# A change to a kernel

A Trainium2 kernel in Tile. Each change is traced through the code before it is run; then its result is given, and at the end why.

## The inputs

From the reference program:

~~~python
D_MODEL = 2048
BATCH = 1
SEQ = 512
DEPTH = 1
CHUNK = 64
Q_BLOCK = 128
D_SSM = D_MODEL // 2
SSD_HEADDIM = 64
SSD_HEADS = D_SSM // SSD_HEADDIM
SSD_GROUPS = 2
SSD_STATE = 128
SSD_CONV = 4
SSD_CONV_DIM = D_SSM + 2 * SSD_GROUPS * SSD_STATE
MLA_V = 128
MLA_HEADS = (D_MODEL - D_SSM) // MLA_V
MLA_NOPE = 128
MLA_ROPE = 64
MLA_Q_RANK = 512
MLA_KV_RANK = 256
ROPE_THETA = 10000.0
D_IN_PROJ = D_SSM + SSD_CONV_DIM + SSD_HEADS + MLA_Q_RANK + MLA_KV_RANK + MLA_ROPE
D_FF = 5632
FFN_CONV = 3
PLE_DIM = 256
NORM_EPS = 1e-6
kernel_name = "hybrid_ssd_mla_convffn_ple_block"
~~~

The reference program's inputs, by name, type and shape:

~~~text
x: float32 [1, 512, 2048]
p: float32 [1, 1, 512, 256]
positions: int32 [1, 512]
mix_norm_w: float32 [1, 2048]
w_in: float32 [1, 2048, 3408]
conv_w: float32 [1, 4, 1536]
conv_b: float32 [1, 1536]
dt_bias: float32 [1, 16]
a_log: float32 [1, 16]
d_skip: float32 [1, 16]
ssd_norm_w: float32 [1, 1024]
q_a_norm_w: float32 [1, 512]
w_q_b: float32 [1, 512, 1536]
kv_a_norm_w: float32 [1, 256]
w_kv_b: float32 [1, 256, 2048]
w_out: float32 [1, 2048, 2048]
ffn_norm_w: float32 [1, 2048]
w_ffn_up: float32 [1, 2048, 11264]
ffn_conv_w: float32 [1, 3, 11264]
ffn_conv_b: float32 [1, 11264]
w_ffn_down: float32 [1, 5632, 2048]
ple_norm_w: float32 [1, 2048]
w_ple_gate: float32 [1, 2048, 2048]
b_ple_gate: float32 [1, 2048]
w_ple_proj: float32 [1, 256, 2048]
ple_post_norm_w: float32 [1, 2048]
final_norm_w: float32 [2048]
~~~

## The kernel

This version passes the check below.

~~~python
import math
from contextlib import ExitStack
import concourse.bass as bass
import concourse.tile as tile
from concourse import mybir
from concourse._compat import with_exitstack
F32 = mybir.dt.float32
F32R = mybir.dt.float32r
I32 = mybir.dt.int32
AF = mybir.ActivationFunctionType
ALU = mybir.AluOpType
AX = mybir.AxisListType
P = 128
S = 512
NT = S // P
DM = 2048
KT = DM // P
D_SSM = 1024
NH = 16
HD = 64
CH = 64
NST = 128
QR = 512
KVR = 256
MH = 8
NOPE = 128
ROPE = 64
VD = 128
DFF = 5632
PLE = 256
EPS = 1e-6
SCALE = 1.0 / math.sqrt(NOPE + ROPE)
BIG = 3.0e38
PI = 3.1415925
RND = 12582912.0
INV710 = 0.0014084508238220826
D710 = 6.0288706728107443e-05
INV2PI = 0.15915494309189535
C2A = 6.28125
C2B = 0.0019350051879882812
C2C = 3.019915981956753e-07
_LAYOUT = [
    ("ident", 128), ("mixg", 16), ("ones", 128), ("mhalf", 4),
    ("strict", 128), ("tri", 128), ("minmask", 128), ("freq", 1), ("sgn", 1),
    ("ffng", 16), ("pleg", 16), ("qag", 4), ("kvag", 2), ("ssdg", 8),
    ("convw", 48), ("convb", 12), ("dskip", 8), ("dtb", 1), ("alog", 1),
    ("fcw", 264), ("fcb", 88),
]
_OFF = {}
_o = 0
for _n, _w in _LAYOUT:
    _OFF[_n] = (_o, _w)
    _o += _w
NCONST = _o
NEARLY = 128 + 16 + 128 + 4
@with_exitstack
def block_kernel(ctx, tc, ins, out, dbg=None, stop=None):
    nc = tc.nc
    PS = bass.MemoryType.PSUM
    x, p, positions, consts = ins["x"], ins["p"], ins["positions"], ins["consts"]
    w_in, w_q_b, w_kv_b, w_out = ins["w_in"], ins["w_q_b"], ins["w_kv_b"], ins["w_out"]
    w_up, w_down = ins["w_ffn_up"], ins["w_ffn_down"]
    w_gate, w_proj = ins["w_ple_gate"], ins["w_ple_proj"]
    cpool = ctx.enter_context(tc.tile_pool(name="cpool", bufs=1))
    small = ctx.enter_context(tc.tile_pool(name="small", bufs=1))
    wpool = ctx.enter_context(tc.tile_pool(name="wpool", bufs=1))
    spool = ctx.enter_context(tc.tile_pool(name="spool", bufs=64))
    dpool = ctx.enter_context(tc.tile_pool(name="dpool", bufs=1, space=bass.MemoryType.DRAM))
    psum = ctx.enter_context(tc.tile_pool(name="psum", bufs=8, space=PS))
    cnt = [0]
    def nm(s):
        cnt[0] += 1
        return f"{s}_{cnt[0]}"
    def slot(name, dt=F32):
        return spool.tile([P, 512], dt, tag="s", name=nm(name))
    def bank(name):
        return psum.tile([P, 512], F32, tag="ps", name=nm(name))
    def tiny(name, w=4, bufs=6):
        return small.tile([P, w], F32, tag=f"t{w}_{bufs}", name=nm(name), bufs=bufs)
    def D(name, ap):
        if dbg is not None:
            dbg(nc, name, ap)
    cst = cpool.tile([P, NCONST], F32, name="cst")
    nc.scalar.dma_start(cst[:, :NEARLY], consts[:, :NEARLY])
    def C(name, a=0, b=None):
        o, w = _OFF[name]
        return cst[:, o + a:o + (w if b is None else b)]
    ident = C("ident")
    ones = C("ones")
    onesr = cpool.tile([P, P], F32R, name="onesr")
    nc.vector.tensor_copy(onesr, ones)
    def shaped(t, shape):
        if len(shape) == 2:
            return t[:, :shape[0] * shape[1]].rearrange("p (a b) -> p a b", a=shape[0])
        return t[:, :shape[0]]
    def wload(src, shape):
        raw = wpool.tile([P, 1024], F32, tag="raw", name=nm("raw"), bufs=3)
        v = shaped(raw, shape)
        nc.sync.dma_start(v, src)
        return v
    def wparts(shape):
        hi = wpool.tile([P, 1024], F32R, tag="hi", name=nm("whi"), bufs=3)
        lo = wpool.tile([P, 1024], F32R, tag="lo", name=nm("wlo"), bufs=3)
        return shaped(hi, shape), shaped(lo, shape)
    def wsplit(src, shape):
        raw = wload(src, shape)
        hi, lo = wparts(shape)
        nc.scalar.copy(hi, raw)
        nc.vector.tensor_tensor(lo, raw, hi.bitcast(F32), ALU.subtract)
        return hi, lo
    def wunit(w, k0, nk, c0, ncol):
        return wsplit(w[k0 * P:(k0 + nk) * P, c0:c0 + ncol].rearrange("(k p) c -> p k c", p=P),
                      (nk, ncol))
    class Stream:
        def __init__(self, specs):
            self.specs, self.i = specs, 0
            self.nxt = wunit(*specs[0])
        def get(self):
            cur = self.nxt
            self.i += 1
            self.nxt = wunit(*self.specs[self.i]) if self.i < len(self.specs) else None
            return cur
    def acc3(ps, a, b, first, last):
        nc.tensor.matmul(ps, a[0], b[0], start=first, stop=False)
        nc.tensor.matmul(ps, a[0], b[1], start=False, stop=False)
        nc.tensor.matmul(ps, a[1], b[0], start=False, stop=last)
    def cols(w, k, m):
        return w[0][:, k, m * P:(m + 1) * P], w[1][:, k, m * P:(m + 1) * P]
    def split(src, name, new=None):
        hi = (new or slot)(name + "h", F32R)
        lo = (new or slot)(name + "l", F32R)
        nc.scalar.copy(hi, src)
        nc.vector.tensor_tensor(lo, src, hi.bitcast(F32), ALU.subtract)
        return hi, lo
    def split_gain(src, g, name):
        hi = slot(name + "h", F32R)
        lo = slot(name + "l", F32R)
        nc.scalar.activation(hi, src, AF.Copy, scale=g)
        nc.vector.scalar_tensor_tensor(lo, src, g, hi.bitcast(F32), ALU.mult, ALU.subtract)
        return hi, lo
    class SumSq:
        def __init__(self, name):
            self.name, self.n, self.acc = name, 0, None
        def add(self, src):
            sq = slot(self.name + "sq")
            nc.scalar.activation(sq, src, AF.Square)
            if self.n == 0:
                self.acc = sq
            else:
                nc.gpsimd.tensor_tensor(self.acc, self.acc, sq, ALU.add)
            self.n += 1
        def tok(self, dim):
            ps = bank(self.name + "ss")
            for t in range(NT):
                nc.tensor.matmul(ps[:, t:t + 1], self.acc[:, t * P:(t + 1) * P], ones[:, 0:1],
                                 start=True, stop=True)
            ms = tiny("ms")
            nc.vector.tensor_scalar(ms, ps[:, :NT], 1.0 / dim, EPS, ALU.mult, ALU.add)
            self.rt = tiny("rt")
            nc.gpsimd.tensor_tensor(self.rt, ms, C("mhalf"), ALU.pow)
            return self.rt
        def diag(self):
            hi = small.tile([P, NT], F32R, tag="rth", name=nm("rth"), bufs=2)
            lo = tiny("rtl")
            nc.vector.tensor_copy(hi, self.rt)
            nc.vector.tensor_tensor(lo, self.rt, hi.bitcast(F32), ALU.subtract)
            self.dg = []
            for v in (hi.bitcast(F32), lo):
                d = slot("dg", F32R)
                nc.vector.tensor_tensor(d.rearrange("p (t q) -> p t q", t=NT),
                                        ident.unsqueeze(1).to_broadcast([P, NT, P]),
                                        v.unsqueeze(2).to_broadcast([P, NT, P]), ALU.mult)
                self.dg.append(d)
        def bcast(self):
            pb = bank(self.name + "bc")
            for i in range(2):
                nc.tensor.matmul(pb, onesr, self.dg[i], start=i == 0, stop=i == 1)
            rb = slot(self.name + "rb")
            nc.scalar.copy(rb, pb)
            return rb
    def drive(main, filler):
        debt = 0.0
        for wait in main:
            debt += wait
            while debt > 0.0 and filler is not None:
                d = next(filler, None)
                if d is None:
                    filler = None
                else:
                    debt -= d
    xd = dpool.tile([KT, P, S], F32, name="xd")
    ph1 = ctx.enter_context(ExitStack())
    ext = ph1.enter_context(tc.tile_pool(name="ext1", bufs=1))
    def eslot(name, dt=F32):
        return ext.tile([P, 512], dt, tag="e", name=nm(name), bufs=8)
    xg = []
    n0 = SumSq("n0")
    idle = slot("idle", mybir.dt.bfloat16)
    nc.vector.memset(idle, 0.0)
    nc.scalar.activation(slot("idle")[:, :8], idle[:, :8], AF.Copy, scale=0.0)
    pwarm = bank("warm")
    for _ in range(8):
        nc.tensor.matmul(pwarm, idle[:, :P], idle, start=True, stop=True)
    psA = [bank(f"pa{m}") for m in range(7)]
    wA = []
    xr = [None]
    def prep_x(kt):
        if kt == 0:
            xr[0] = shaped(wpool.tile([P, 1024], F32, tag="raw", name=nm("raw"), bufs=3), (NT, 256))
            for i in range(2):
                nc.sync.dma_start(xr[0][:, :, i * P:(i + 1) * P],
                                  x[:, i * P:(i + 1) * P].rearrange("(t p) f -> p t f", p=P))
        elif kt % 2 == 0:
            xr[0] = wload(x[:, kt * P:(kt + 2) * P].rearrange("(t p) f -> p t f", p=P), (NT, 256))
        pt = bank("xt")
        for t in range(NT):
            nc.tensor.transpose(pt[:, t * P:(t + 1) * P], xr[0][:, t, (kt % 2) * P:(kt % 2 + 1) * P], ident)
        xg.append(split_gain(pt, C("mixg", kt, kt + 1), "xg"))
        xt = slot("xt")
        nc.vector.tensor_copy(xt, pt)
        nc.gpsimd.dma_start(xd[kt], xt)
        n0.add(xt)
    def prep_w(kt):
        raw = wload(w_in[kt * P:(kt + 1) * P, 2560:3408], (848,))
        hi, lo = wparts((848,))
        for a, b, o in (((0, 256, 16), (256, 832, 16)) if kt == 0 else ((0, 832, 16),)) + ((832, 848, -832),):
            nc.scalar.copy(hi[:, a:b], raw[:, a + o:b + o])
            nc.vector.tensor_tensor(lo[:, a:b], raw[:, a + o:b + o], hi[:, a:b].bitcast(F32), ALU.subtract)
        wA.append((hi, lo))
    lead = 3
    nx = nw = 0
    for kt in range(KT):
        while nx < min(KT, kt + 1 + min(lead, kt + 1)):
            prep_x(nx)
            nx += 1
        while nw < min(KT, kt + 2):
            prep_w(nw)
            nw += 1
        if kt == 3:
            nc.sync.dma_start(cst[:, NEARLY:], consts[:, NEARLY:])
        if kt == KT - 1:
            n0.tok(DM)
            n0.diag()
        hi, lo = wA[kt]
        for m in range(7):
            if kt == KT - 1 and m == 5:
                rb0 = n0.bcast()
            c0, c1 = m * P, min(848, (m + 1) * P)
            acc3(psA[m][:c1 - c0], (hi[:, c0:c1], lo[:, c0:c1]), xg[kt], kt == 0, kt == KT - 1)
    order = [4, 5, 0, 1, 2, 3] + [-4, -3, -2, -1]
    st = Stream([(w_in, u * 4, 4, 1024 + g * 256, 256) for g in order for u in range(4)])
    nq, nk = SumSq("nq"), SumSq("nk")
    qa, kva = [], []
    for m in range(6):
        t = slot("qa")
        nc.vector.tensor_tensor(t, psA[m], rb0, ALU.mult)
        (qa if m < 4 else kva).append(t)
        (nq if m < 4 else nk).add(t)
    kd = slot("kd")
    nc.vector.tensor_tensor(kd[:80], psA[6][:80], rb0[:80], ALU.mult)
    D("qa", qa[0])
    D("kd", kd[:80])
    def softplus_dt():
        dta = slot("dta")
        nc.gpsimd.memset(dta[:64], 0.0)
        xb = slot("xb")
        nc.vector.tensor_copy(xb[:16], kd[64:80])
        nc.vector.tensor_scalar(xb[:16], xb[:16], C("dtb")[:16], None, ALU.add)
        ax = slot("ax")
        nc.vector.scalar_tensor_tensor(ax[:16], xb[:16], -1.0, xb[:16], ALU.mult, ALU.max)
        ex = slot("ex")
        nc.scalar.activation(ex[:16], ax[:16], AF.Exp, scale=-1.0)
        ea = tiny("ea", 1)
        nc.scalar.activation(ea[:16], C("alog")[:16], AF.Exp)
        den = slot("den")
        nc.vector.tensor_scalar(den[:16], ex[:16], 2.0, None, ALU.add)
        nc.vector.reciprocal(den[:16], den[:16])
        nc.vector.tensor_tensor(ex[:16], ex[:16], den[:16], ALU.mult)
        nc.vector.tensor_tensor(den[:16], ex[:16], ex[:16], ALU.mult)
        pl = ax
        nc.vector.tensor_scalar(pl[:16], den[:16], 1.0 / 17, None, ALU.mult)
        for c in (15, 13, 11, 9, 7, 5, 3):
            nc.vector.scalar_tensor_tensor(pl[:16], pl[:16], 1.0 / c, den[:16], ALU.add, ALU.mult)
        nc.vector.scalar_tensor_tensor(pl[:16], pl[:16], 1.0, ex[:16], ALU.add, ALU.mult)
        nc.vector.tensor_scalar(xb[:16], xb[:16], 0.0, None, ALU.max)
        nc.vector.scalar_tensor_tensor(dta[:16], pl[:16], 2.0, xb[:16], ALU.mult, ALU.add)
        nc.vector.tensor_scalar(dta[32:48], dta[:16], ea[:16], -1.0, ALU.mult, ALU.mult)
        D("dta", dta[:64])
        return dta
    dta = softplus_dt()
    xs = ext.tile([P, 8, S], F32, tag="big", name="xs", bufs=1)
    bc = {}
    zt = [None] * 8
    conv_done = set()
    def conv_x(j, ps):
        u = slot("u")
        nc.vector.tensor_tensor(u, ps, rb0, ALU.mult)
        o = slot("cv")
        cw = C("convw", j * 4, j * 4 + 4)
        nc.scalar.activation(o, u, AF.Identity, scale=cw[:, 3:4], bias=C("convb", j, j + 1))
        for d in (1, 2, 3):
            nc.vector.scalar_tensor_tensor(o[:, d:], u[:, :S - d], cw[:, 3 - d:4 - d], o[:, d:],
                                           ALU.mult, ALU.add)
        if j < 8:
            dst = xs[:, j]
        else:
            dst = slot("bc")
            bc[j - 8] = dst
        nc.scalar.activation(dst, o, AF.Silu)
        conv_done.add(j)
    def in_proj_rest():
        for g in order:
            ps = [bank("pd"), bank("pd")]
            for u in range(4):
                w = st.get()
                for m in range(2):
                    for k in range(4):
                        acc3(ps[m], cols(w, k, m), xg[u * 4 + k], u == 0 and k == 0, u == 3 and k == 3)
                if u == 3:
                    for m in range(2):
                        if g >= 0:
                            conv_x(g * 2 + m, ps[m])
                        else:
                            j = (g + 4) * 2 + m
                            zt[j] = slot("z")
                            nc.vector.tensor_tensor(zt[j], ps[m], rb0, ALU.mult)
                yield 5.2
    def rope_tables():
        posi = slot("posi", I32)
        nc.sync.dma_start(posi, positions[0:1, :].to_broadcast([P, S]))
        ang = slot("ang")
        nc.vector.tensor_copy(ang, posi)
        nc.vector.tensor_scalar(ang, ang, C("freq"), None, ALU.mult)
        q1 = slot("q1")
        nc.vector.tensor_scalar(q1, ang, INV710, RND, ALU.mult, ALU.add)
        nc.vector.tensor_scalar(q1, q1, RND, None, ALU.subtract)
        q1h = slot("q1h", F32R)
        nc.vector.tensor_copy(q1h, q1)
        q1l = slot("q1l")
        nc.vector.tensor_tensor(q1l, q1, q1h.bitcast(F32), ALU.subtract)
        nc.vector.scalar_tensor_tensor(ang, q1h.bitcast(F32), -710.0, ang, ALU.mult, ALU.add)
        nc.vector.scalar_tensor_tensor(ang, q1l, -710.0, ang, ALU.mult, ALU.add)
        nc.vector.tensor_scalar(q1, q1, D710, None, ALU.mult)
        q3 = slot("q3")
        nc.vector.tensor_tensor(q3, ang, q1, ALU.add)
        nc.vector.tensor_scalar(q3, q3, INV2PI, RND, ALU.mult, ALU.add)
        nc.vector.tensor_scalar(q3, q3, RND, None, ALU.subtract)
        for cc in (C2A, C2B, C2C):
            nc.vector.scalar_tensor_tensor(ang, q3, -cc, ang, ALU.mult, ALU.add)
        nc.vector.tensor_tensor(ang, ang, q1, ALU.add)
        nc.vector.tensor_scalar(ang, ang, PI, -PI, ALU.min, ALU.max)
        sint, cost = slot("sint"), slot("cost")
        nc.scalar.activation(sint, ang, AF.Sin)
        nc.scalar.activation(cost, ang, AF.Sin, scale=0.5)
        nc.vector.tensor_tensor(cost, cost, cost, ALU.mult)
        nc.vector.tensor_scalar(cost, cost, -2.0, 1.0, ALU.mult, ALU.add)
        nc.vector.tensor_scalar(sint, sint, C("sgn"), None, ALU.mult)
        return sint, cost
    def rotate(dst, src, rows, co, si):
        tmp = slot("rt")
        for b0 in range(0, rows, 64):
            nc.vector.tensor_tensor(tmp[b0:b0 + 32], src[b0 + 32:b0 + 64], si[b0 + 32:b0 + 64], ALU.mult)
            nc.vector.tensor_tensor(tmp[b0 + 32:b0 + 64], src[b0:b0 + 32], si[b0:b0 + 32], ALU.mult)
        nc.vector.tensor_tensor(dst[:rows], src[:rows], co[:rows], ALU.mult)
        nc.vector.tensor_tensor(dst[:rows], dst[:rows], tmp[:rows], ALU.add)
    A = {}
    def mla_prep():
        yield 15.0
        nq.tok(QR)
        A["rk_t"] = nk.tok(KVR)
        yield 5.0
        nq.diag()
        nk.diag()
        yield 3.0
        A["rq"] = nq.bcast()
        A["rk"] = nk.bcast()
        yield 2.0
        sint, cost = rope_tables()
        yield 15.0
        kr = slot("kr")
        rotate(kr, kd, 64, cost, sint)
        nc.vector.tensor_copy(kr[64:128], kr[:64])
        A["kr"] = kr
        A["krh"], A["krl"] = split(kr, "kr")
        D("kr", kr)
        A["cosq"], A["sinq"] = slot("cosq"), slot("sinq")
        nc.vector.tensor_tensor(A["cosq"], cost, A["rq"], ALU.mult)
        nc.vector.tensor_tensor(A["sinq"], sint, A["rq"], ALU.mult)
        yield 7.0
    def mla_split():
        A["kg"] = [split_gain(kva[j], C("kvag", j, j + 1), "kg") for j in range(2)]
        yield 0.0
        A["qg"] = [split_gain(qa[j], C("qag", j, j + 1), "qg") for j in range(4)]
        yield 3.0
    dense = in_proj_rest()
    drive(mla_prep(), dense)
    while not conv_done.issuperset((8, 9, 10, 11, 0, 1, 2, 3)):
        next(dense)
    D("xs", xs[:, 0])
    D("b0", bc[0])
    dtt = small.tile([P, 4, 64], F32, name="dtt")
    cda = small.tile([P, 8, 16], F32, name="cda")
    dtt = small.tile([P, NT, 64], F32, name="dtt")
    cda = small.tile([P, NT, 16], F32, name="cda")
    adh = small.tile([P, NT, 16], F32R, name="adh")
    adl = small.tile([P, NT, 16], F32, name="adl")
    strictr = cpool.tile([P, P], F32R, name="strictr")
    def ssd_setup():
        yield 5.0
        pdt = bank("pdt")
        for q in range(NT):
            nc.tensor.transpose(pdt[:, q * 64:(q + 1) * 64], dta[:64, q * P:(q + 1) * P], ident[:64, :64])
        nc.vector.tensor_copy(dtt, pdt[:, :256].rearrange("p (q c) -> p q c", q=NT))
        nc.vector.tensor_copy(adh, dtt[:, :, 32:48])
        nc.vector.tensor_tensor(adl, dtt[:, :, 32:48], adh.bitcast(F32), ALU.subtract)
        nc.vector.tensor_copy(strictr, C("strict"))
        yield 3.0
        pcd = bank("pcd")
        for q in range(1, NT - 1):
            nc.tensor.matmul(pcd[:, q * 16:(q + 1) * 16], ones, dtt[:, q, 32:48], start=True, stop=True)
        nc.scalar.activation(cda[:, 1:NT - 1], pcd[:, 16:(NT - 1) * 16].rearrange("p (c h) -> p c h", h=16), AF.Exp)
    def h3(t, h=8):
        return t.rearrange("p (h d) -> p h d", h=h)
    def ssd_group(g):
        G = {}
        cb_, cc_ = bc[g], bc[2 + g]
        hst = [None]
        hs = slice(g * 8, g * 8 + 8)
        def seg_a(q):
            cs = slice(q * P, (q + 1) * P)
            v = G[q] = {}
            if q > 0:
                ab = v["ab"] = eslot("ab")
                nc.gpsimd.tensor_copy(h3(ab), dtt[:, q, 32 + g * 8:40 + g * 8].unsqueeze(2).to_broadcast([P, 8, HD]))
            v["rh"] = []
            for hh in range(2):
                for i, part in enumerate((adh.bitcast(F32), adl)):
                    t = eslot("rh", F32R)
                    h0 = g * 8 + hh * 4
                    eng = nc.vector if i == 0 else nc.gpsimd
                    eng.tensor_tensor(h3(t, 4), part[:, q, h0:h0 + 4].unsqueeze(2).to_broadcast([P, 4, P]),
                                      C("tri").unsqueeze(1).to_broadcast([P, 4, P]), ALU.mult)
                    v["rh"].append(t)
            px = bank("px")
            for j in range(4):
                nc.tensor.transpose(px[:, j * P:(j + 1) * P], xs[:, g * 4 + j, cs], ident)
            pb = bank("pb")
            nc.tensor.transpose(pb[:, :P], cb_[:, cs], ident)
            nc.tensor.matmul(pb[:, P:2 * P], cb_[:, cs], cc_[:, cs], start=True, stop=True)
            xdt = v["xdt"] = slot("xdt")
            nc.vector.tensor_tensor(h3(xdt), h3(px), dtt[:, q, hs].unsqueeze(2).to_broadcast([P, 8, HD]), ALU.mult)
            bt = v["bt"] = small.tile([P, P], F32, tag="bt", name=nm("bt"), bufs=2)
            nc.scalar.copy(bt, pb[:, :P])
            cbm = v["cbm"] = small.tile([P, P], F32, tag="cbm", name=nm("cbm"), bufs=2)
            nc.vector.tensor_tensor(cbm, pb[:, P:2 * P], C("tri"), ALU.mult)
        def seg_b(q):
            v = G[q]
            v["el"] = []
            if q < NT - 1:
                xdd = v["xdd"] = slot("xdd")
            for hh in range(2):
                pg = bank("pg")
                for i in range(2):
                    nc.tensor.matmul(pg, strictr, v["rh"][hh * 2 + i], start=i == 0, stop=i == 1)
                el = slot("el")
                nc.scalar.activation(el, pg, AF.Exp)
                if q < NT - 1:
                    hc = slice(hh * 256, hh * 256 + 256)
                    nc.vector.tensor_tensor(h3(xdd[:, hc], 4), h3(v["xdt"][:, hc], 4),
                                            h3(el, 4)[:, :, P - 1:P].to_broadcast([P, 4, HD]), ALU.mult)
                nc.vector.tensor_tensor(h3(el, 4), h3(el, 4), v["cbm"].unsqueeze(1).to_broadcast([P, 4, P]),
                                        ALU.mult)
                v["el"].append(el)
            if q > 0:
                pe = bank("pe")
                for j in range(4):
                    nc.tensor.matmul(pe[:, j * P:(j + 1) * P], v["ab"][:, j * P:(j + 1) * P], C("tri"),
                                     start=True, stop=True)
                ec = v["ec"] = slot("ec")
                nc.scalar.activation(ec, pe, AF.Exp)
        def seg_c(q):
            v = G[q]
            if q > 0:
                po = v["po"] = bank("po")
                for j in range(4):
                    nc.tensor.matmul(po[:, j * P:(j + 1) * P], hst[0][:, j * P:(j + 1) * P],
                                     cc_[:, q * P:(q + 1) * P], start=True, stop=True)
            if q < NT - 1:
                hn = slot("hst")
                if q > 0:
                    nc.vector.tensor_tensor(h3(hn), h3(hst[0]), cda[:, q, hs].unsqueeze(2).to_broadcast([P, 8, HD]),
                                            ALU.mult)
                pst = bank("pst")
                nc.tensor.matmul(pst, v["bt"], v["xdd"], start=True, stop=True)
                if q > 0:
                    nc.vector.tensor_tensor(hn, pst, hn, ALU.add)
                else:
                    nc.scalar.copy(hn, pst)
                hst[0] = hn
            py = v["py"] = bank("py")
            for h in range(8):
                nc.tensor.matmul(py[(h % 2) * 64:(h % 2) * 64 + 64, (h // 2) * P:(h // 2 + 1) * P],
                                 v["xdt"][:, h * HD:(h + 1) * HD], v["el"][h // 4][:, (h % 4) * P:(h % 4 + 1) * P],
                                 start=True, stop=True)
            xv = xs[:, g * 4:g * 4 + 4, q * P:(q + 1) * P]
            nc.gpsimd.tensor_tensor(xv, xv, C("dskip", g * 4, g * 4 + 4).unsqueeze(2).to_broadcast([P, 4, P]),
                                    ALU.mult)
            if q > 0:
                yt = slot("yt")
                nc.vector.tensor_tensor(yt, v["po"], v["ec"], ALU.mult)
                nc.vector.tensor_tensor(yt, py, yt, ALU.add)
                nc.gpsimd.tensor_tensor(xv, xv, h3(yt, 4), ALU.add)
            else:
                nc.vector.tensor_tensor(xv, h3(py, 4), xv, ALU.add)
            del G[q]
        seg_a(0)
        yield 4.0
        seg_b(0)
        yield 3.0
        for q in range(NT):
            if q < NT - 1:
                seg_a(q + 1)
            yield 4.0
            seg_c(q)
            if q < NT - 1:
                yield 1.5
                seg_b(q + 1)
                yield 3.0
    y_parts = {}
    def gate_norm(g):
        ny = SumSq("ny")
        js = range(g * 4, g * 4 + 4)
        for j in js:
            nc.scalar.activation(zt[j], zt[j], AF.Silu)
        for j in js:
            nc.vector.tensor_tensor(zt[j], zt[j], xs[:, j], ALU.mult)
            ny.add(zt[j])
        yield 2.0
        ny.tok(512)
        ny.diag()
        yield 4.0
        rb = ny.bcast()
        for j in js:
            nc.vector.tensor_tensor(zt[j], zt[j], rb, ALU.mult)
            y_parts[j] = split_gain(zt[j], C("ssdg", j, j + 1), "ys")
        yield 4.0
    drive(ssd_setup(), dense)
    for g in range(2):
        while not conv_done.issuperset(range(g * 4, g * 4 + 4)):
            next(dense)
        drive(ssd_group(g), dense)
    while zt[3] is None:
        next(dense)
    drive(gate_norm(0), dense)
    drive(mla_split(), dense)
    for _ in dense:
        pass
    D("y", xs[:, 0])
    D("y7", xs[:, 7])
    rq, rk, rk_t, kg, kr, krh, krl, cosq, sinq, qg = [
        A[n] for n in ("rq", "rk", "rk_t", "kg", "kr", "krh", "krl", "cosq", "sinq", "qg")]
    ym = [None]
    def mla_weights(hp):
        wq = []
        for u in range(2):
            raw = wload(w_q_b[u * 256:(u + 1) * 256, hp * 384:(hp + 1) * 384]
                        .rearrange("(k p) c -> p k c", p=P), (2, 384))
            hi, lo = wparts((2, 384))
            for a, b, w, o in ((0, 256, 128, 0), (256, 384, 64, 128)):
                for k in range(2):
                    rv = raw[:, k].rearrange("p (h c) -> p h c", h=2)[:, :, o:o + w]
                    hv = hi[:, k, a:b].rearrange("p (h c) -> p h c", h=2)
                    lv = lo[:, k, a:b].rearrange("p (h c) -> p h c", h=2)
                    nc.scalar.copy(hv, rv)
                    nc.vector.tensor_tensor(lv, rv, hv.bitcast(F32), ALU.subtract)
            wq.append((hi, lo))
        return wq
    def mla_pair(hp):
        qn, kn, kf, qf, qst = [], [], [], [], []
        wkv = wunit(w_kv_b, 0, 2, hp * 512, 512)
        for m in range(2):
            ps = bank("pk")
            for kt in range(2):
                acc3(ps, cols(wkv, kt, 2 * m), kg[kt], kt == 0, kt == 1)
            t = slot("kf")
            nc.vector.tensor_tensor(t, ps, rk, ALU.mult)
            kf.append(t)
            kn.append(split(t, "kn"))
        wq = mla_weights(hp)
        for m in range(3):
            ps = bank("pq")
            for kt in range(4):
                acc3(ps, cols(wq[kt // 2], kt % 2, m), qg[kt], kt == 0, kt == 3)
            t = slot("qf")
            if m < 2:
                nc.vector.tensor_tensor(t, ps, rq, ALU.mult)
            else:
                rotate(t, ps, 128, cosq, sinq)
            qf.append(t)
            if m < 2:
                qn.append(split(t, "qn"))
                continue
            for i in range(2):
                r, o = slice(i * 64, i * 64 + 64), slice(64 - i * 64, 128 - i * 64)
                st_ = slot("qs", F32R)
                nc.scalar.copy(st_[r], t[r])
                nc.vector.tensor_tensor(st_[o], t[r], st_[r].bitcast(F32), ALU.subtract)
                qst.append(st_)
        wv = [t.rearrange("p k (h c) -> p k h c", h=2)[:, :, :, P:] for t in wkv]
        vh, vl = eslot("vh", F32R), eslot("vl", F32R)
        v2 = eslot("v2", F32R)
        vf = eslot("vf")
        vp = []
        for t in range(NT):
            ps = bank("pv")[:, :256]
            for kt in range(2):
                acc3(ps, (kg[kt][0][:, t * P:(t + 1) * P], kg[kt][1][:, t * P:(t + 1) * P]),
                     (wv[0][:, kt], wv[1][:, kt]), kt == 0, kt == 1)
            rkt = rk_t[:, t:t + 1]
            if t < 3:
                hi, lo = (vh[:, t * 256:(t + 1) * 256], vl[:, t * 256:(t + 1) * 256]) if t < 2 \
                    else (v2[:, :256], v2[:, 256:])
                nc.scalar.activation(hi, ps, AF.Copy, scale=rkt)
                nc.vector.scalar_tensor_tensor(lo, ps, rkt, hi.bitcast(F32), ALU.mult, ALU.subtract)
                vp.append((hi, lo))
            else:
                nc.scalar.activation(vf[:, :256], ps, AF.Copy, scale=rkt)
                vp.append(vf[:, :256])
        if hp == 0:
            D("qn", qf[0])
            D("qr", qf[2])
            D("kn", kf[0])
            D("v3", vp[3])
        yield 5.0
        prob = {}
        def scores(i):
            rr = slice(i * 64, i * 64 + 64)
            for qb in range(NT):
                qs = slice(qb * P, (qb + 1) * P)
                n = (qb + 1) * P
                ps = bank("psc")
                if qb == 0:
                    nc.tensor.matmul(ps[:, :n], qf[i][:, qs], kf[i][:, :n], start=True, stop=False)
                    nc.tensor.matmul(ps[:, :n], qf[2][rr, qs], kr[rr, :n], start=False, stop=True)
                else:
                    acc3(ps[:, :n], (qn[i][0][:, qs], qn[i][1][:, qs]),
                         (kn[i][0][:, :n], kn[i][1][:, :n]), True, False)
                    nc.tensor.matmul(ps[:, :n], qst[i][:, qs], krh[:, :n], start=False, stop=False)
                    nc.tensor.matmul(ps[:, :n], qst[i][rr, qs], krl[rr, :n], start=False, stop=True)
                nc.vector.tensor_tensor(ps[:, qb * P:n], ps[:, qb * P:n], C("minmask"), ALU.min)
                mx = tiny("mx", 1, 8)
                nc.vector.reduce_max(mx, ps[:, :n], AX.X)
                nc.vector.tensor_scalar(mx, mx, -SCALE, None, ALU.mult)
                pr = slot("pr")
                sm = tiny("sm", 1, 8)
                nc.scalar.activation(pr[:, :n], ps[:, :n], AF.Exp, scale=SCALE, bias=mx, accum_out=sm)
                rs = tiny("rs", 1, 8)
                nc.vector.reciprocal(rs, sm)
                nc.vector.tensor_scalar(pr[:, :n], pr[:, :n], rs, None, ALU.mult)
                prob[i, qb] = pr
        pt_parts = {}
        def transposes(i):
            for kb in range(NT):
                pt = bank("pt")
                for qb in range(kb, NT):
                    nc.tensor.transpose(pt[:, qb * P:(qb + 1) * P], prob[i, qb][:, kb * P:(kb + 1) * P], ident)
                cs = slice(kb * P, S)
                if kb < 3:
                    ph, pl = slot("ph", F32R), slot("pl", F32R)
                    nc.scalar.copy(ph[:, cs], pt[:, cs])
                    nc.vector.tensor_tensor(pl[:, cs], pt[:, cs], ph[:, cs].bitcast(F32), ALU.subtract)
                    pt_parts[i, kb] = (ph, pl)
                else:
                    pf = small.tile([P, P], F32, tag="pf", name=nm("pf"), bufs=2)
                    nc.scalar.copy(pf, pt[:, cs])
                    pt_parts[i, kb] = pf
        def values(i):
            pv = bank("po")
            hc = slice(i * P, (i + 1) * P)
            for kb in range(NT):
                cs = slice(kb * P, S)
                pp = pt_parts[i, kb]
                if kb < 3:
                    acc3(pv[:, cs], (vp[kb][0][:, hc], vp[kb][1][:, hc]), (pp[0][:, cs], pp[1][:, cs]),
                         kb == 0, False)
                else:
                    nc.tensor.matmul(pv[:, cs], vp[kb][:, hc], pp, start=False, stop=True)
            j = hp * 2 + i
            if j == 0:
                ym[0] = ext.tile([P, 8, S], F32R, tag="big", name="ymh", bufs=1)
            hi, lo = ym[0][:, j], slot("ymlo", F32R)
            nc.scalar.copy(hi, pv)
            nc.vector.tensor_tensor(lo, pv, hi.bitcast(F32), ALU.subtract)
            y_parts[8 + j] = (hi, lo)
        scores(0)
        yield 5.0
        scores(1)
        yield 2.0
        transposes(0)
        yield 4.0 if hp else 10.0
        values(0)
        transposes(1)
        yield 6.0
        values(1)
    xT = [None] * KT
    def w_out_gen(half, st, done):
        for cu in range(8):
            ps = [bank("pw"), bank("pw")]
            for u in range(2):
                w = st.get()
                for m in range(2):
                    for k in range(4):
                        acc3(ps[m], cols(w, k, m), y_parts[half * 8 + u * 4 + k], u == 0 and k == 0,
                             u == 1 and k == 3)
                if u == 1:
                    for m in range(2):
                        j = cu * 2 + m
                        if xT[j] is None:
                            xT[j] = slot("xT")
                            nc.sync.dma_start(xT[j], xd[j])
                        nc.vector.tensor_tensor(xT[j], ps[m], xT[j], ALU.add)
                        done(j)
                yield 5.2
    def w_out_specs(half):
        return [(w_out, half * 8 + u * 4, 4, cu * 256, 256) for cu in range(8) for u in range(2)]
    pnd = dpool.tile([NT, 4, P, 512], F32, name="pnd")
    prs = small.tile([P, NT], F32, name="prs")
    def proj_gen():
        praw = wload(p.rearrange("(t p) f -> p t f", p=P), (NT, 256))
        pp = []
        for k in range(2):
            pt = bank("ppt")
            for t in range(NT):
                nc.tensor.transpose(pt[:, t * P:(t + 1) * P], praw[:, t, k * P:(k + 1) * P], ident)
            pp.append(split(pt, "pT"))
        yield 1.7
        pss = small.tile([P, NT, 4], F32, name="pss")
        for nb in range(4):
            w = wunit(w_proj, 0, 2, nb * 512, 512)
            for t in range(NT):
                ts = slice(t * P, (t + 1) * P)
                ps = bank("pp")
                for k in range(2):
                    acc3(ps, (pp[k][0][:, ts], pp[k][1][:, ts]), (w[0][:, k], w[1][:, k]), k == 0, k == 1)
                pr = slot("prj")
                nc.scalar.copy(pr, ps)
                nc.gpsimd.dma_start(pnd[t, nb], pr)
                nc.scalar.activation(pr, ps, AF.Square, accum_out=pss[:, t, nb:nb + 1])
            yield 5.2
        ms = tiny("ms")
        nc.vector.reduce_sum(ms, pss, AX.X)
        nc.vector.tensor_scalar(ms, ms, 1.0 / DM, EPS, ALU.mult, ALU.add)
        nc.gpsimd.tensor_tensor(prs, ms, C("mhalf"), ALU.pow)
    def chain(*gens):
        for g in gens:
            yield from g
    def mla():
        for hp in range(4):
            yield from mla_pair(hp)
    main = mla()
    gn = gate_norm(1)
    next(gn)
    next(main)
    next(gn)
    next(main)
    next(gn)
    fill = chain(w_out_gen(0, Stream(w_out_specs(0)), lambda j: None), proj_gen())
    drive(main, fill)
    for _ in fill:
        pass
    n1 = SumSq("n1")
    xg = [None] * KT
    def renorm(j, gname, nsum):
        xg[j] = split_gain(xT[j], C(gname, j, j + 1), "xg")
        nsum.add(xT[j])
    NCK = DFF // 512
    def up_specs(c):
        return [(w_up, u * 4, 4, part * DFF + c * 512 + h * 256, 256)
                for h in range(2) for part in range(2) for u in range(4)]
    def down_specs(c):
        return [(w_down, c * 4, 4, cu * 256, 256) for cu in range(8)]
    specs = w_out_specs(1) + up_specs(0)
    for c in range(NCK):
        specs += (up_specs(c + 1) if c + 1 < NCK else []) + down_specs(c)
    specs += [(w_gate, u * 2, 2, nb * 512, 512) for nb in range(4) for u in range(8)]
    st = Stream(specs)
    for _ in w_out_gen(1, st, lambda j: renorm(j, "ffng", n1)):
        pass
    D("x1", xT[5])
    ph1.close()
    ph2 = ctx.enter_context(ExitStack())
    ext2 = ph2.enter_context(tc.tile_pool(name="ext2", bufs=1))
    def fslot(name, dt=F32):
        return ext2.tile([P, 512], dt, tag="f", name=nm(name), bufs=16)
    rbf = [None]
    def ffn_conv(t, ps):
        u = fslot("u")
        nc.vector.tensor_tensor(u, ps, rbf[0], ALU.mult)
        o = fslot("o")
        cw = C("fcw", t * 3, t * 3 + 3)
        nc.scalar.activation(o, u, AF.Identity, scale=cw[:, 2:3], bias=C("fcb", t, t + 1))
        for d in (1, 2):
            nc.vector.scalar_tensor_tensor(o[:, d:], u[:, :S - d], cw[:, 2 - d:3 - d], o[:, d:],
                                           ALU.mult, ALU.add)
        return o
    def ffn_up(c):
        gp = []
        for h in range(2):
            pss = []
            for part in range(2):
                ps = [bank("pu"), bank("pu")]
                for u in range(4):
                    w = st.get()
                    for m in range(2):
                        for k in range(4):
                            acc3(ps[m], cols(w, k, m), xg[u * 4 + k], u == 0 and k == 0, u == 3 and k == 3)
                    if c == 0 and h == 0 and part == 1:
                        if u == 0:
                            n1.tok(DM)
                            n1.diag()
                        elif u == 1:
                            rbf[0] = n1.bcast()
                pss.append(ps)
            for m in range(2):
                t = c * 4 + h * 2 + m
                a = ffn_conv(t, pss[0][m])
                b = ffn_conv(44 + t, pss[1][m])
                nc.scalar.activation(a, a, AF.Silu)
                nc.vector.tensor_tensor(a, a, b, ALU.mult)
                gp.append(split(a, "g"))
                if t == 0:
                    D("g0", a)
        return gp
    n2 = SumSq("n2")
    def ffn_down(c, gp, last):
        for cu in range(8):
            w = st.get()
            for m in range(2):
                j = cu * 2 + m
                ps = bank("pn")
                for k in range(4):
                    acc3(ps, cols(w, k, m), gp[k], k == 0, k == 3)
                nc.vector.tensor_tensor(xT[j], ps, xT[j], ALU.add)
                if last:
                    renorm(j, "pleg", n2)
    gp = ffn_up(0)
    for c in range(NCK):
        gn = ffn_up(c + 1) if c + 1 < NCK else None
        ffn_down(c, gp, c == NCK - 1)
        gp = gn
    D("x2", xT[5])
    ph2.close()
    ext3 = ctx.enter_context(tc.tile_pool(name="ext3", bufs=1))
    bcs = []
    for name in ("ple_post_norm_w", "b_ple_gate", "final_norm_w"):
        b = ext3.tile([P, DM], F32, name=name)
        nc.sync.dma_start(b, ins[name][0:1, :].to_broadcast([P, DM]))
        bcs.append(b)
    pwb, bgb, fwb = bcs
    fss = small.tile([P, NT, 4], F32, name="fss")
    fms = small.tile([P, NT], F32, name="fms")
    xk, pn = {}, {}
    def x_back(nb, t):
        px = bank("pxt")
        for j in range(4):
            nc.tensor.transpose(px[:, j * P:(j + 1) * P], xT[nb * 4 + j][:, t * P:(t + 1) * P], ident)
        xk[t, nb] = slot("xk")
        nc.scalar.copy(xk[t, nb], px)
    def embed(nb, t):
        cs = slice(nb * 512, (nb + 1) * 512)
        pn[t, nb] = slot("pn")
        nc.sync.dma_start(pn[t, nb], pnd[t, nb])
        nc.vector.scalar_tensor_tensor(pn[t, nb], pn[t, nb], prs[:, t:t + 1], pwb[:, cs], ALU.mult, ALU.mult)
    rt2 = [None]
    gts = {}
    def gate_a(t, nb, ps):
        gt = gts[t, nb] = ext3.tile([P, 512], F32, tag="gt", name=nm("gt"), bufs=4)
        nc.vector.scalar_tensor_tensor(gt, ps, rt2[0][:, t:t + 1], bgb[:, nb * 512:(nb + 1) * 512],
                                       ALU.mult, ALU.add)
        nc.scalar.activation(gt, gt, AF.Sigmoid)
    def gate_b(t, nb):
        cs = slice(nb * 512, (nb + 1) * 512)
        gt, o = gts[t, nb], pn[t, nb]
        nc.vector.tensor_tensor(o, gt, o, ALU.mult)
        nc.vector.tensor_tensor(o, xk[t, nb], o, ALU.add)
        nc.scalar.activation(gt, o, AF.Square, accum_out=fss[:, t, nb:nb + 1])
        if nb < 3:
            nc.gpsimd.tensor_tensor(o, o, fwb[:, cs], ALU.mult)
        if nb == 2:
            nc.vector.reduce_sum(fms[:, t:t + 1], fss[:, t, :3], AX.X)
            nc.vector.tensor_scalar(fms[:, t:t + 1], fms[:, t:t + 1], 1.0 / DM, EPS, ALU.mult, ALU.add)
    frs = {}
    def final_a(t):
        ms = tiny("fm", 1, 4)
        nc.vector.tensor_scalar(ms, fss[:, t, 3:4], 1.0 / DM, fms[:, t:t + 1], ALU.mult, ALU.add)
        frs[t] = tiny("fr", 1, 4)
        nc.gpsimd.tensor_tensor(frs[t], ms, C("mhalf", 0, 1), ALU.pow)
    def final_b(t, nb):
        cs = slice(nb * 512, (nb + 1) * 512)
        o, fr = pn[t, nb], frs[t]
        if nb == 3:
            nc.vector.scalar_tensor_tensor(o, o, fr, fwb[:, cs], ALU.mult, ALU.mult)
        elif nb == 2 and t == NT - 1:
            nc.vector.tensor_scalar(o, o, fr, None, ALU.mult)
        else:
            nc.scalar.activation(o, o, AF.Copy, scale=fr)
        (nc.scalar if nb == 1 and t == NT - 1 else nc.sync).dma_start(out[t * P:(t + 1) * P, cs], o)
    def gate_mm(ps, t, w, kt):
        ts = slice(t * P, (t + 1) * P)
        acc3(ps, (xg[kt][0][:, ts], xg[kt][1][:, ts]), (w[0][:, kt % 2], w[1][:, kt % 2]),
             kt == 0, kt == KT - 1)
    for nb in range(4):
        ps = [bank("pg") for _ in range(NT)]
        late = 3 if nb == 3 else 0
        for u in range(8 - late):
            w = st.get()
            for k in range(2):
                for t in range(NT):
                    gate_mm(ps[t], t, w, u * 2 + k)
            if nb == 0 and u >= 1 and u <= 4:
                for t in range(NT):
                    x_back(u - 1, t)
            if nb == 0 and u == 5:
                rt2[0] = n2.tok(DM)
            if u == 4:
                for t in range(NT):
                    embed(nb, t)
        if late:
            ws = [st.get() for _ in range(late)]
            with tc.manual_schedule():
                for t in range(NT):
                    for i, w in enumerate(ws):
                        for k in range(2):
                            gate_mm(ps[t], t, w, (8 - late + i) * 2 + k)
                    gate_a(t, nb, ps[t])
                    if t > 0:
                        for i in (3, 0, 1):
                            final_b(t - 1, i)
                    gate_b(t, nb)
                    if t > 0:
                        final_b(t - 1, 2)
                    final_a(t)
                for i in (2, 0, 1, 3):
                    final_b(NT - 1, i)
        else:
            for t in range(NT):
                gate_a(t, nb, ps[t])
            for t in range(NT):
                gate_b(t, nb)
_INV_FREQ = [
    1.0, 0.7498942017555237, 0.5623413324356079, 0.4216965138912201,
    0.3162277638912201, 0.23713737726211548, 0.17782793939113617, 0.1333521455526352,
    0.10000000149011612, 0.0749894231557846, 0.05623413249850273, 0.04216964915394783,
    0.03162277489900589, 0.023713737726211548, 0.017782794311642647, 0.013335213996469975,
    0.009999999776482582, 0.007498942315578461, 0.005623413249850273, 0.0042169648222625256,
    0.003162277629598975, 0.0023713738191872835, 0.0017782794311642647, 0.0013335214462131262,
    0.0010000000474974513, 0.0007498941849917173, 0.000562341301701963, 0.0004216965171508491,
    0.0003162277571391314, 0.00023713737027719617, 0.00017782794020604342, 0.0001333521504420787,
]
_W = ["w_in", "w_q_b", "w_kv_b", "w_out", "w_ffn_up", "w_ffn_down", "w_ple_gate", "w_ple_proj"]
def _arrays(inputs):
    import numpy as np
    a = {k: np.ascontiguousarray(v) for k, v in inputs.items()}
    f = np.float32
    def cols(v):
        return v.reshape(-1, P).T
    def pad(v):
        o = np.zeros((P, v.shape[1]), f)
        o[:v.shape[0]] = v
        return o
    i, j = np.arange(P)[:, None], np.arange(P)[None, :]
    fr = np.array(_INV_FREQ, f)
    parts = {
        "ident": np.eye(P, dtype=f),
        "ones": np.ones((P, P), f),
        "mhalf": np.full((P, 4), -0.5, f),
        "strict": (i > j).astype(f),
        "tri": (i <= j).astype(f),
        "minmask": np.where((i < CH) & (j >= CH), -BIG, BIG).astype(f),
        "freq": np.tile(fr, 4)[:, None],
        "sgn": np.where((np.arange(P) % 64) < 32, 1.0, -1.0).astype(f)[:, None],
        "mixg": cols(a["mix_norm_w"]), "ffng": cols(a["ffn_norm_w"]), "pleg": cols(a["ple_norm_w"]),
        "qag": cols(a["q_a_norm_w"]), "kvag": cols(a["kv_a_norm_w"]), "ssdg": cols(a["ssd_norm_w"]),
        "convw": a["conv_w"].reshape(4, 12, P).transpose(2, 1, 0).reshape(P, 48),
        "convb": cols(a["conv_b"]),
        "dskip": np.repeat(a["d_skip"].reshape(8, 2), HD, axis=1).T,
        "dtb": pad(a["dt_bias"].reshape(16, 1)), "alog": pad(a["a_log"].reshape(16, 1)),
        "fcw": a["ffn_conv_w"].reshape(3, 88, P).transpose(2, 1, 0).reshape(P, 264),
        "fcb": cols(a["ffn_conv_b"]),
    }
    d = {"consts": np.ascontiguousarray(np.concatenate([parts[n] for n, _ in _LAYOUT], axis=1))}
    d["x"] = a["x"].reshape(S, DM)
    d["p"] = a["p"].reshape(S, PLE)
    d["positions"] = a["positions"].reshape(1, S)
    for k in _W:
        d[k] = a[k].reshape(a[k].shape[1:])
    d["b_ple_gate"] = a["b_ple_gate"].reshape(1, DM)
    d["ple_post_norm_w"] = a["ple_post_norm_w"].reshape(1, DM)
    d["final_norm_w"] = a["final_norm_w"].reshape(1, DM)
    return d
def kernel(**inputs):
    import numpy as _np
    import concourse.bacc as _bacc
    import concourse.tile as _tile
    from concourse import mybir as _mybir
    from concourse.bass_utils import run_bass_kernel_spmd as _run
    nc = _bacc.Bacc("TRN2", target_bir_lowering=False, num_devices=1)
    arrays, aps = {}, {}
    for name, a in _arrays(inputs).items():
        arrays[f"in_{name}_dram"] = a
        aps[name] = nc.dram_tensor(f"in_{name}_dram", a.shape, _mybir.dt.from_np(a.dtype),
                                   kind="ExternalInput").ap()
    out = nc.dram_tensor("out_0_dram", (S, DM), F32, kind="ExternalOutput").ap()
    with _tile.TileContext(nc) as tc:
        block_kernel(tc, aps, out)
    r = _run(nc, [arrays], core_ids=[0])
    return r.results[0]["out_0_dram"].reshape(1, S, DM)
~~~

## The check

Each version is built for the chip and then run in the instruction-level simulator with its race detector on. The run must end, and the outputs must be finite and agree with the reference within bounds. A version can fail by a data race, a semaphore race, a deadlock, NaN or inf, wrong values, a read of memory that it has not written, or a refusal by the build. The simulator fills memory that was never written with NaN and refuses most reads of bytes that still belong to an earlier tile. Tile gives a tile its slot at its first write; tiles of one tag take their slots in the order in which the code first writes them, while other ready work may be reordered; a deadlock over slots is found when the kernel is built. The race detector takes semaphore waits and drains, with what follows from them, as order. Queue order serves between TensorE's matmuls and transposes, except in the row-tile case below; on another engine it does not order a compute instruction's write after an earlier compute instruction's read, whatever the distance. It also counts as data races, when nothing orders them, two engines on one PSUM bank and 32-partition quadrant, reads included; two matmuls from different row tiles of one tiling mode into one bank and quadrant; and two Pool instructions in which different Q7 cores both read or both write the same 16 partitions, the cores being counted from each operand's start partition. A wait on an engine's compute instruction covers its earlier compute instructions. Most reads of SBUF or PSUM bytes last written under another tensor's name are refused, padding included.

## Change 1, to the kernel above

~~~diff
--- before.py
+++ after.py
@@ -64,7 +64,7 @@
     cpool = ctx.enter_context(tc.tile_pool(name="cpool", bufs=1))
     small = ctx.enter_context(tc.tile_pool(name="small", bufs=1))
     wpool = ctx.enter_context(tc.tile_pool(name="wpool", bufs=1))
-    spool = ctx.enter_context(tc.tile_pool(name="spool", bufs=64))
+    spool = ctx.enter_context(tc.tile_pool(name="spool", bufs=56))
     dpool = ctx.enter_context(tc.tile_pool(name="dpool", bufs=1, space=bass.MemoryType.DRAM))
     psum = ctx.enter_context(tc.tile_pool(name="psum", bufs=8, space=PS))
     cnt = [0]
~~~

### Trace

1. The diff has one hunk: `spool` goes from `bufs=64` to `bufs=56`. It touches only tag `"s"`, meaning every `slot(...)` tile, [128, 512], with slots of 2048 B per partition. No PSUM bank, shape, index, DRAM tile or other pool tag changes. The pool shrinks from 131072 B to 114688 B per partition, so space only gets easier.

2. The question is therefore how many `"s"` tiles must be live at one time. A slot comes back only after its tile's last accessor. Each phase with long-lived tiles needs a count.

3. First phase. `prep_x` appends `xg` hi and lo: 16 × 2 = 32 slots, read until the last `in_proj_rest` group. Added are `rb0` 1, `qa` 4 and `kva` 2, making 39. Then come `bc` 4 and the `mla_prep` results that stay (`rq`, `rk`, `kr`, `krh`, `krl`, `cosq`, `sinq`) 7, making 50. Up to eight `zt` tiles and the SSD temporaries `xdt`, `xdd`, `el`, `ec`, `hst`, `yt` come on top. This is tight at 56, but `xg` dies as the dense filler ends, and reordering blurs the exact peak. Left open; no verdict is drawn from it.

4. Second half of `w_out`. `xT` holds 16. `y_parts[8..15]` keep their hi halves in `ym` (pool `ext1`) and only `ymlo` in `"s"`: 8. `renorm` adds two `xg` tiles per j. After cu=6 that is 28, plus `n1.acc` and one square: 16 + 8 + 28 + 2 = 54. The `ymlo` tiles are last read by the cu=7 matmuls, before the last four `xg` tiles are written. This fits in 56.

5. FFN entry, `ffn_up(0)`. Live are `xT` 16 (updated in place by every `ffn_down`, then read in `x_back`) and `xg` 32 (read by `acc3(ps[m], cols(w, k, m), xg[u * 4 + k], ...)` for every chunk up to c=10). `n1.acc` dies in `n1.tok(DM)`; the two `dg` tiles die in `n1.bcast()`. But `rbf[0] = n1.bcast()` returns `rb = slot(...)`, read in `ffn_conv` by `nc.vector.tensor_tensor(u, ps, rbf[0], ALU.mult)` for every chunk. It stays live until `ffn_up(10)`. Permanent total: 16 + 32 + 1 = 49.

6. What remains is 56 − 49 = 7 slots. `gp.append(split(a, "g"))` runs for h=0,1 and m=0,1: four pairs, 8 slots. t=0 takes slots 50 and 51, t=1 takes 52 and 53, t=2 takes 54 and 55, and t=3 hi takes 56. The t=3 lo tile has no slot; it is the 57th.

7. Can anything release one? `gp[0]` to `gp[2]` are read by `ffn_down(0)`, whose `acc3(ps, cols(w, k, m), gp[k], k == 0, k == 3)` goes through all four k for each of 16 outputs. Each group must read `gp[3][1]` to close and release its bank. With 8 banks, at most 8 groups could be open with k=0..2 done, whatever the reordering, so the last reads of `gp[0]` at cu=7 cannot be reached.

8. Could a permanent tile be released by running ahead? `xg` and `rb` end at `ffn_up(10)`. Each chunk leaves four `a` tiles in tag `"f"` waiting for their splits, and that tag has `bufs=16`. The splits of later chunks also queue behind the missing lo tile, since one tag is first written in code order. After about four chunks `fslot` is exhausted. The weight stream has the same trouble: units of `down_specs(0)` sit between `up_specs(1)` and `up_specs(2)` in a three-buffer tag, and cannot be released while `ffn_down(0)` stalls. `xT` is needed even later. No release exists.

9. Cross-check with 64: 49 + 8 = 57 fits, and `gn` starts with 7 free slots. Its eighth waits for `gp` to die in `ffn_down(c)`, which does not need `gn`. That version has a way out; 56 has none, short by exactly one slot.

10. Last phase: `x_back` and `embed` want 32 more tiles beside `xg` 32, with `xT` leaving as they come; this is never reached.

11. Ranking: the cycle in steps 6 to 8 holds on every schedule. The t=3 lo tile waits for a slot held by tiles whose last readers wait for that tile. Step 3 might stall sooner, with the same kind of failure. The forecast is a slot deadlock found when the kernel is built.

Verdict before the run: it deadlocks (chance of passing: 3 in 100).

### Result

The version deadlocked.

~~~text
DeadlockException: Deadlock detected!
Tile gl_1350_6452 (needed by I-6454, InstTensorTensor from kernel.py::133) is waiting for a slot of tag 's' of pool 'spool' (bufs=56); all of that tag's slots are held by gh_1303_6153, gh_1309_6171, gh_1343_6433, gh_1349_6451, gl_1304_6154, gl_1310_6172, gl_1344_6434, n1rb_1292_6077, xT_1040_4802, xT_1041_4805, xT_1091_4995, xT_1092_4998, xT_699_3384, xT_700_3387, xT_722_3495, xT_723_3498, xT_792_3798, xT_793_3801, xT_846_3997, xT_847_4000, xT_916_4300, xT_917_4303, xT_970_4499, xT_971_4502, xgh_1158_5309, xgh_1161_5316, xgh_1172_5386, xgh_1175_5394, xgh_1186_5464, xgh_1189_5472, xgh_1200_5542 [cut]
Tile whi_1442_7085 (needed by I-7087, InstTensorCopy from kernel.py::108) is waiting for a slot of tag 'hi' of pool 'wpool' (bufs=3); all of that tag's slots are held by whi_1417_6951, whi_1432_7017, whi_1437_7051.
Tile raw_1456_7185 (needed by I-7186, InstDMACopy from kernel.py::99) is waiting for a slot of tag 'raw' of pool 'wpool' (bufs=3); all of that tag's slots are held by raw_1441_7083, raw_1446_7117, raw_1451_7151.
If the tiles on a line above must be live at the same time, raise bufs= for their tag or give some of them another tag.
  line 1014, in kernel: with _tile.TileContext(nc) as tc:
~~~

## Trying a fix

Steps 5 and 6 found this: gl_1350_6452 is the 57th tile, beside seven gh/gl tiles, n1rb_1292_6077 and the 48 xT and xg tiles, part of whose list is cut. Moving the long-lived n1rb to ext2's tag f closes it while spool stays at 56.

~~~diff
--- before.py
+++ after.py
@@ -172,9 +172,9 @@
                                         v.unsqueeze(2).to_broadcast([P, NT, P]), ALU.mult)
                 self.dg.append(d)
-        def bcast(self):
+        def bcast(self, new=None):
             pb = bank(self.name + "bc")
             for i in range(2):
                 nc.tensor.matmul(pb, onesr, self.dg[i], start=i == 0, stop=i == 1)
-            rb = slot(self.name + "rb")
+            rb = (new or slot)(self.name + "rb")
             nc.scalar.copy(rb, pb)
             return rb
@@ -820,5 +820,5 @@
                             n1.diag()
                         elif u == 1:
-                            rbf[0] = n1.bcast()
+                            rbf[0] = n1.bcast(fslot)
                 pss.append(ps)
             for m in range(2):
~~~

The FFN then needs 16 + 32 + 8 = 56 slots, with no slack; the next chunk's split waits for ffn_down(c), which needs no slot. Tag f keeps 15 for its short-lived tiles, and ext2 does not grow. In ffn_down(10) the matmuls free gp without waiting for renorm. The tail peaks near 53: 32 xg, 16 xk, 4 pn and n2.acc. The earlier phases are left alone, so the main risk is a miscount later. Chance of passing: 90 in 100.

The patched version passed the check.

The pass confirms that 56 slots serve every phase once `n1rb` is in tag `"f"`; it does not measure how near 53 the tail comes, and nothing ran on a chip. The patch cures the fault. It gives up one of the 16 `"f"` buffers to a long-lived tile. Passing `split` an `ext2` allocator for the `g` tiles would be another place, which was not run.

## Why change 1 failed

The rule comes from the account of Tile under "The check" and from the message: a tile takes its slot at its first write, and a held slot is not available. A tag must therefore hold its long-lived tiles and the whole set that a consumer needs before it can release any of them. With `bufs=64` these lines were protected by 7 slots above the 57 needed.

On a chip. The build stops while the instructions are being ordered, so no program exists and nothing reaches a chip.

The trace in hindsight. The forecast was right, and steps 5 to 7 decided it. Step 8 is false in "Each chunk leaves four `a` tiles": chunk 0 leaves one, that of t=3, since the other three splits complete. The exhaustion of `fslot` "After about four chunks" is false too: only `up_specs(1)` comes before `down_specs(0)`, so the weight stream stops the run-ahead before chunk 2, with five `a` tiles waiting at most. No message line shows `fslot` full, whereas the stalled weight stream is there. Step 3 left its peak open; the build reaching the FFN settles that the earlier phases did not stop first. The trace never counted the attention phase; the pass of the patched version, still with `bufs=56`, closes it and the last phase as well. Step 10 misleads by giving the last phase's 32 tiles as one sum: beside 32 `xg` they would make 64, above 56, but they are not all live together, since `gate_b` reads the four `xk` tiles of one `nb` for the last time before the code reaches the `embed` that writes the next four `pn` tiles. No second fault was named.

To carry over. When `bufs` of a shared tag is cut, count in every phase the tiles with readers still to come plus the whole set that the next consumer needs before it can release any, and compare that sum with the new number.
